# A change to a kernel

A Trainium2 kernel in raw Bass. Each change is traced through the code before it is run; then its result is given, and at the end why.

## The inputs

From the reference program:

~~~python
D_MODEL = 1024
BATCH = 1
SEQ = 256
DEPTH = 1
D_MIX = D_MODEL
ATTN_HEADS = 8
HEAD_DIM = 64
D_ATTN = ATTN_HEADS * HEAD_DIM
CONV_GROUPS = 8
D_CONV = D_MIX - D_ATTN
CONV_WIDTH = 3
IDX_HEADS = 8
IDX_DIM = 64
MAX_TOPK = 256
Q_BLOCK = 128
PEER_HEADS = 8
PEER_KEYS = 128
PEER_EXPERTS = PEER_KEYS * PEER_KEYS
PEER_HALF = 128
PEER_QDIM = 2 * PEER_HALF
PEER_TOPK = 16
EPS = 1e-6
SPLITS = [D_ATTN, D_ATTN, D_ATTN, D_CONV, D_CONV, D_CONV, IDX_HEADS * IDX_DIM, IDX_DIM, IDX_HEADS]
D_IN = sum(SPLITS)
DEPTH_2 = 2
N_Q_HEADS = 8
N_KV_HEADS = 2
ATTN_WIDTH = N_Q_HEADS * HEAD_DIM
KV_WIDTH = N_KV_HEADS * HEAD_DIM
WINDOW = 128
ATTN_BLOCK = 128
GMLP_GROUPS = 4
GMLP_GROUP_DIM = 128
GMLP_WIDTH = GMLP_GROUPS * GMLP_GROUP_DIM
CHUNK = 128
SPLITS_2 = (ATTN_WIDTH, KV_WIDTH, KV_WIDTH, ATTN_WIDTH,
          GMLP_WIDTH, GMLP_WIDTH, GMLP_WIDTH, D_MODEL, D_MODEL)
IN_WIDTH = sum(SPLITS_2)
ALPHA = (2 * DEPTH_2) ** 0.25
BETA = (8 * DEPTH_2) ** -0.25
LN_EPS = 1e-5
def setup_inputs(seed=0):
    out = dict(first_inputs(seed))
    for name, value in second_inputs(seed + 1).items():
        if name != "x":
            out[name + "_2"] = value
    return out
def setup_inputs(seed=0):
    import zlib
    import numpy as np
    out = dict(_drawn_inputs(seed))
    spreads = {}
    factors = {'norm2_w': 3.552,
     'q_norm_w': 8.0,
     'k_norm_w': 8.0,
     'conv_b': 8.0,
     'attn_out_norm_w': 4.049,
     'conv_out_norm_w': 4.512,
     'b_in_2': 8.0,
     'attn_sinks_2': 58.396,
     'gmlp_ln_g_2': 64.0,
     'gmlp_ln_b_2': 64.0,
     'b_spatial_2': 29.177,
     'b_out_2': 3.041}
    for name, (base, spread) in spreads.items():
        noise = np.random.default_rng([zlib.crc32(name.encode()), seed]).standard_normal(out[name].shape)
        drawn = base * np.exp(spread * noise) if base else spread * noise
        out[name] = __import__('jax').numpy.asarray(drawn.astype(out[name].dtype))
    for name, factor in factors.items():
        out[name] = (out[name] * factor).astype(out[name].dtype)
    return out
~~~

## The kernel

This version passes the check below. Parts that the changes do not touch are left out, as marked.

~~~python
from collections import namedtuple
from contextlib import ExitStack
import concourse.bass as bass
from concourse import mybir
ALU = mybir.AluOpType
ACT = mybir.ActivationFunctionType
AX = mybir.AxisListType.X
F32 = mybir.dt.float32
F32R = mybir.dt.float32r
I32 = mybir.dt.int32
U32 = mybir.dt.uint32
P = 128
T = 256
NT = T // P
D = 1024
KC = D // P
HEADS, DH = 8, 64
HC = HEADS * DH // P
TOPK = 64
IDX_SCALE = (64 ** -0.5) * (8 ** -0.5)
ATT_SCALE = DH ** -0.5
EXPERT_HEADS, KEYS, PICKS = 8, 128, 16
LAYERS = 2
ALPHA = (2 * LAYERS) ** 0.25
RMS_EPS, LN_EPS = 1e-6, 1e-5
LOW = -3.0e38
MASKED = -1.0e30
RING = 4
PRING = 4
WUNIT = KC * 256
WPIECE = KC * P
ADA_RING = 5
UNIT_0_AFTER = 12
ADA_TILES = 6 * D // P
ROWS = 8
U_LEAD = 3
ROUTE_AT = 8
N1W, N2W, B_ADA, CONV_W, CONV_B, ATT_W, CNV_W, Q_W, K_W, COLS = 0, 8, 16, 64, 76, 80, 84, 88, 89, 90
BQ, BK, BUG, BZG, BZA, BGA, BGG, BOUT, LNG, LNB, LCOLS = 0, 4, 5, 9, 13, 17, 25, 33, 41, 49, 57
RV, RVG, RSP, LROWS = 0, 128, 640, 1152
def halves(name, n=512, chunks=KC, width=256):
    return [(name, at, min(width, n - at), chunks) for at in range(0, n, width)]
# ... lines 43 to 46 left out
MIX_UNITS = len(UNITS_1)
def queries_of(h):
    return ("wq", h * 2 * KEYS, 2 * KEYS, KC)
def keys_of(h):
    return ("sub", h * 2 * KEYS, 4 * KEYS, 1)
PARKED = (2, 3, 4)
# ... lines 53 to 58 left out
def pieces(units):
    out, place = [], 0
    for n, (name, at, width, chunks) in enumerate(units):
        for j in range(width // P):
            out.append(Piece(n, j * P, chunks, place))
            place += 1
        place += name == "idx"
    return out, -(-place // PRING) * PRING
ADA_AFTER = {3: range(16, 21), 6: (21, 22), 7: (23, 24), 8: (25, 26), 9: (27, 28), 18: range(29, 34), 22: range(40, 48)}
ADA_AFTER_PARKED = range(34, 40)
# ... lines 69 to 74 left out
def ada_column(n):
    return n if n >= 2 * KC else n // 2 + (KC if n % 2 == 0 else 0)
def starts(units):
    at = [0]
    for _, _, width, chunks in units:
        at.append(at[-1] + width * chunks)
    return at
AT_1, AT_2 = starts(ALL_UNITS_1), starts(UNITS_2)
SHARED = 6
EARLY_HEADS = 6
ROUTE_STEPS = 24
LAYER_STEPS = 32
assert N2 % RING == 0
def head1(h):
    return 2 * (h % 4) + h // 4
class Chain:
    def __init__(self, eng, sem, spare=None):
        self.eng, self.sem, self.base, self.n, self.spare = eng, sem, 0, 0, spare
    def mark(self, ins):
        self.n += 1
        ins.then_inc(self.sem, 1)
    def wait(self, back=0):
        self.eng.wait_ge(self.sem, self.base + self.n - back)
        if self.spare is not None:
            self.eng.sem_inc(self.spare)
    def link(self, ins):
        self.mark(ins)
        self.wait()
    def enter(self, i, per):
        self.start = self.base + self.n
        self.base, self.n, self.per = i * per + self.start, 0, per
    def leave(self, trips):
        assert self.n == self.per, (self.n, self.per)
        self.base, self.n, self.spare = self.start + trips * self.per, 0, None
def build(nc, a, out):
    ctx = ExitStack()
    with ctx:
        def sb(name, shape, dt=F32):
            return ctx.enter_context(nc.sbuf_tensor(name, shape, dt))
        def sem(name):
            return ctx.enter_context(nc.semaphore(name))
# ... lines 116 to 121 left out
        xT = sb("xT", [P, KC, T])
        hT = sb("hT", [P, KC, T])
        work = sb("work", [P, 8192])
        wsT = sb("wsT", [P, LAYERS * 4, P])
# ... lines 126 to 148 left out
            def __init__(self, ap, at=0):
                self.ap, self.at = ap, at
            def take(self, n):
                self.at += n
                assert self.at <= self.ap.shape[1]
                return self.ap[:, self.at - n:self.at]
# ... lines 155 to 162 left out
        parked = [flat[:, (ROWS + 2 * k) * D:(ROWS + 2 * k + 2) * D] for k in range(len(PARKED))]
# ... lines 164 to 219 left out
        ya2T = qT
        sga = hT
        w4 = Area(work[:, :])
        xb = w4.take(KC * T).rearrange("p (c t) -> p c t", t=T)
        res = w4.take(KC * T).rearrange("p (c t) -> p c t", t=T)
        bias8 = w4.take(HEADS * T).rearrange("p (h k) -> p h k", k=T)
        sq2 = pt2[:, 0:KC * T].rearrange("p (c t) -> p c t", t=T)
        lnv = w4.take(LAYERS * 2 * 512).rearrange("p (l k f) -> p l k f", l=LAYERS, k=2)
        distance = rstd[:, :].bitcast(I32)
        def full(ap):
            return ap.bitcast(F32)
        pj = ctx.enter_context(nc.psum_tensor("pj", [P, 2, 512], F32))
        aux = ctx.enter_context(nc.psum_tensor("aux", [P, 6, 512], F32))
        h2_tok = [pj[:, :, :].rearrange("p b n -> p (b n)"), aux[:, 0:2, :].rearrange("p b n -> p (b n)")]
        x_loaded, c_loaded, cols_loaded, par_loaded = sem("x_loaded"), sem("c_loaded"), sem("cols_loaded"), sem("par_loaded")
        w_loaded = [sem(f"w_loaded{s}") for s in range(RING)]
        parked_loaded = [sem(f"parked_loaded{k}") for k in range(len(PARKED))]
        ada_loaded = [sem(f"ada_loaded{s}") for s in range(ADA_RING)]
        ada_used = sem("ada_used")
        pool_chain, dve_chain, act_chain = sem("pool_chain"), sem("dve_chain"), sem("act_chain")
        pool_spare, dve_spare, sp_spare = sem("pool_spare"), sem("dve_spare"), sem("sp_spare")
        const_ready = sem("const_ready")
        c_silu = sem("c_silu")
        squares = sem("squares")
        sums = sem("sums")
        h_weighted, rstd_ready, mod_ready = sem("h_weighted"), sem("rstd_ready"), sem("mod_ready")
        std_ready = sem("std_ready")
        h_ready = sem("h_ready")
        h_scaled = sem("h_scaled")
        proj = sem("proj")
        w_hi = {"a": sem("w_hi_act"), "p": sem("w_hi_pool")}
        w_lo = {"d": sem("w_lo_dve"), "p": sem("w_lo_pool")}
        h_split, mix_hi, mix_split = sem("h_split"), sem("mix_hi"), sem("mix_split")
        xh_ready, x_split = sem("xh_ready"), sem("x_split")
        y_hi, y_split, merged_hi, merged_split = sem("y_hi"), sem("y_split"), sem("merged_hi"), sem("merged_split")
        taken_act, taken_dve = sem("taken_act"), sem("taken_dve")
        idx_raw, idx_relu, idx_score, idx_causal, keep_ready = (
            sem("idx_raw"), sem("idx_relu"), sem("idx_score"), sem("idx_causal"), sem("keep_ready"))
        qk_sq, qk_sum, qk_std, qk_ready = sem("qk_sq"), sem("qk_sum"), sem("qk_std"), sem("qk_ready")
        u_ready, conv_y, conv_sq, conv_sum, conv_std, conv_done = (
            sem("u_ready"), sem("conv_y"), sem("conv_sq"), sem("conv_sum"), sem("conv_std"), sem("conv_done"))
        def at(l, per, k):
            return k if l is None else l * per + k
        names = ("logits", "negmax", "probs", "p_turned", "p_out", "summed", "y_ready",
                 "y_sq", "y_std", "y_turned", "y_done", "sink_in", "sink_exp")
        att1 = {s: sem(f"att1_{s}") for s in names}
        att2 = {s: sem(f"att2_{s}") for s in names}
        queries, queries_out = sem("queries"), sem("queries_out")
        expert_scores, scores_out = sem("expert_scores"), sem("scores_out")
        late_loaded = sem("late_loaded")
        h2_turned = sem("h2_turned")
        s_taken, routed, gate_exp, dots_act, diag_ready = (
            sem("s_taken"), sem("routed"), sem("gate_exp"), sem("dots_act"), sem("diag_ready"))
        u_loaded = [sem(f"u_loaded{s}") for s in range(ROWS)]
        v_loaded = [sem(f"v_loaded{s}") for s in range(ROWS)]
        u_used, v_used = sem("u_used"), sem("v_used")
        peer_out, peer_turned, x_ready = sem("peer_out"), sem("peer_turned"), sem("x_ready")
        bias_iota, bias_lin, bias_ready = sem("bias_iota"), sem("bias_lin"), sem("bias_ready")
        vn_ready, vn_std, vn_stat = sem("vn_ready"), sem("vn_std"), sem("vn_stat")
        mixed, yg_ready, gated = sem("mixed"), sem("yg_ready"), sem("gated")
        xb_ready = sem("xb_ready")
        means, centred, centred_sq, variances, ln_std, ln_scaled = (
            sem("means"), sem("centred"), sem("centred_sq"), sem("variances"), sem("ln_std"), sem("ln_scaled"))
        stored = sem("stored")
        BANKS_1 = [2] * 2 + [1] * 2 + [2] * 4 + [1] * NT + [2] * 6 + [2] * 4
        BANKS_2 = [2] * 2 + [1] * 2 + [1] * NT + [2] * 6 + [2] * 8 + [2] * 12
        OWN_1 = ["a"] * (4 + 2 + 4 + 4 + NT + 4 + 4 + 4) + ["d"] * 8
        OWN_2 = ["a"] * (4 + 1 + 1 + NT + 4 + 4 + 4 + 8 + 8) + ["d"] * 24
        M1, M2 = len(OWN_1), len(OWN_2)
        assert len(BANKS_1) % 2 == 0 and len(BANKS_2) % 2 == 0
        def seats(banks):
            out, m = [], 0
            for b, n in enumerate(banks):
                out += [(b, j, m, m + n) for j in range(n)]
                m += n
            return out
        SEATS_1, SEATS_2 = seats(BANKS_1), seats(BANKS_2)
        assert len(SEATS_1) == M1 and len(SEATS_2) == M2
        def chunk_out(m, l=None, width=T):
            b, j, _, _ = (SEATS_1 if l is None else SEATS_2)[m]
            return pj[:, b % 2, j * T:j * T + width]
        def chunk_wait(eng, m, l=None):
            if l is None:
                eng.wait_ge(proj, SEATS_1[m][3])
            else:
                eng.wait_ge(proj, l * M2 + (M1 + SEATS_2[m][3]))
        def done(units, token_major):
            n, out = 0, []
            for name, at, width, _ in units:
                for j in range(width // P):
                    if name not in token_major:
                        n += 1
                        out.append(n)
                    else:
                        n += NT if at and j == 0 else 0
                        out.append(n if at else n + 1)
                n += name == "idx"
            return out
        DONE_1 = done(UNITS_1[:MIX_UNITS], ("v",))
        DONE_2 = done(UNITS_2, ("vg",))
        assert DONE_1[-1] == M1 and DONE_2[-1] == M2
        A1, D1 = OWN_1.count("a"), OWN_1.count("d")
        A2, D2 = OWN_2.count("a"), OWN_2.count("d")
        def bank_free(pe, m, l=None):
            own, at_ = (OWN_1, SEATS_1) if l is None else (OWN_2, SEATS_2)
            b, j, first, _ = at_[m]
            if j == 0 and b >= 2:
                last = at_[first - 1][2]
                who = own[last - 1]
                n = own[:last].count(who)
                taken_ = {"a": taken_act, "d": taken_dve}[who]
                if l is None:
                    pe.wait_ge(taken_, n)
                else:
                    pe.wait_ge(taken_, l * {"a": A2, "d": D2}[who] + {"a": A1, "d": D1}[who] + n)
        def w_wait(eng, n, l=None):
            if l is None:
                eng.wait_ge(w_loaded[n % RING], 16 * (n // RING + 1))
            else:
                eng.wait_ge(w_loaded[(N1 + n) % RING], l * (16 * N2 // RING) + 16 * ((N1 + n) // RING + 1))
        def w_slot(n, l=None):
            _, _, width, chunks = (UNITS_1 if l is None else UNITS_2)[n]
            s = n % RING if l is None else (N1 + n) % RING
            return wring[:, s, 0:chunks * width].rearrange("p (k n) -> p k n", n=width)
        def parts(n, l=None):
            piece = (PIECES_1 if l is None else PIECES_2)[n]
            return [z[:, piece.place % PRING, 0:piece.chunks * P].rearrange("p (k n) -> p k n", n=P) for z in (whi, wlo)]
        def part_pairs(n):
            def at_(k, l):
                s = (PIECES_1 if l is None else PIECES_2)[n].place % PRING
                return [z[:, s:s + 2, k * P:(k + 1) * P] for z in (whi, wlo)]
            return at_
        def piece_of_unit(n, l=None):
            piece = (PIECES_1 if l is None else PIECES_2)[n]
            return w_slot(piece.unit, l)[:, :, piece.column:piece.column + P]
        def split_hi(eng, n, l=None):
# ... lines 356 to 359 left out
            if before:
                if l is None:
                    eng.wait_ge(proj, DONE_1[before[-1]])
                else:
                    eng.wait_ge(proj, l * M2 + (M1 + DONE_2[before[-1]]))
            elif l is not None:
                last = [k for k, z in enumerate(plan) if z.place <= plan[n].place - PRING + span][-1]
                eng.wait_ge(proj, l * M2 + (M1 + DONE_2[last] - M2))
            if l is None or HI_2[n] == "a":
                nc.scalar.copy(parts(n, l)[0], piece_of_unit(n, l)).then_inc(w_hi["a"], 1)
# ... lines 370 to 372 left out
        def split_lo(eng, who, n, l=None):
            assert (LO_1 if l is None else LO_2)[n] == who
            if l is None:
                eng.wait_ge(w_hi["a"], n + 1)
            else:
                by = HI_2[n]
                eng.wait_ge(w_hi[by], l * HI_2.count(by) + ((len(LO_1) if by == "a" else 0) + HI_2[:n + 1].count(by)))
            hi, lo = parts(n, l)
            eng.tensor_tensor(lo, piece_of_unit(n, l), full(hi), ALU.subtract).then_inc(w_lo[who], 1)
        def split_wait(eng, n, l=None):
            if l is None:
                eng.wait_ge(w_lo[LO_1[n]], LO_1[:n + 1].count(LO_1[n]))
            else:
                who = LO_2[n]
                eng.wait_ge(w_lo[who], l * LO_2.count(who) + (LO_1.count(who) + LO_2[:n + 1].count(who)))
        def last_piece(u, plan):
            return max(n for n, z in enumerate(plan) if z.unit == u)
        def q1(h, t):
            return qn[64 * (h // 4):64 * (h // 4) + 64, h % 4, t * P:(t + 1) * P]
        def k1(h, s):
            return kn[64 * (h // 4):64 * (h // 4) + 64, h % 4, 0:s]
        def q2(h, t):
            return qT[64 * (h // 4):64 * (h // 4) + 64, h % 4, t * P:(t + 1) * P]
        def k2(h, s):
            return kT[64 * (h // 4):64 * (h // 4) + 64, 0:s]
        def probs(buf, t, h):
            s = (t + 1) * P
            return buf[t][:, h * s:(h + 1) * s]
        def probs_T(buf, t, s):
            return buf[t][:, s * HEADS * P:(s + 1) * HEADS * P].rearrange("p (h q) -> p h q", q=P)
        def logit_bank(t, h):
            return aux[:, h // 4, (h % 4) * P:(h % 4 + 1) * P] if t == 0 else \
                aux[:, 2 + h // 2, (h % 2) * T:(h % 2 + 1) * T]
        block = ctx.enter_context(nc.Block())
        @block.sync
        def _(sp):
            sp.dma_start(xT[:, :, :], a["xT"].rearrange("c p t -> p c t")).then_inc(x_loaded, 16)
            def load_ada(n):
                if n >= ADA_RING:
                    sp.wait_ge(ada_used, n - ADA_RING + 1)
                sp.dma_start(ada[:, n % ADA_RING, :], a["w_ada"][ada_column(n)]).then_inc(ada_loaded[n % ADA_RING], 16)
            def load_unit(n):
                sp.dma_start(wring[:, n % RING, 0:AT_1[n + 1] - AT_1[n]], a["w1"][:, AT_1[n]:AT_1[n + 1]]).then_inc(w_loaded[n % RING], 16)
# ... lines 416 to 419 left out
            for n, (name, at, width, chunks) in enumerate(UNITS_1):
                if n >= RING:
                    was = n - RING
                    if was < MIX_UNITS:
                        split_wait(sp, last_piece(was, PIECES_1))
                        if UNITS_1[was][0] == "idx":
                            sp.wait_ge(proj, DONE_1[last_piece(was, PIECES_1)] + 1)
                    elif UNITS_1[was][0] == "wq":
                        sp.wait_ge(queries, UNITS_1[was][1] // P + 2)
# ... lines 429 to 464 left out
        def _(pool):
# ... lines 466 to 484 left out
            for c in range(KC):
                pool.wait_ge(h_weighted, c + 1)
                pool.tensor_tensor(hT[:, c, :], hT[:, c, :], rstd[:, :], ALU.mult).then_inc(h_scaled, 1)
            for n in range(4, 10):
                split_lo(pool, "p", n)
# ... lines 490 to 503 left out
            def gather(which, par, i, j):
                table, at, loaded, used = (a["peer_u"], 0, u_loaded, u_used) if which == "u" else (a["peer_v"], ROWS, v_loaded, v_used)
                if which == "v" and j < 2 * len(PARKED):
                    pool.wait_ge(queries, 2 * PARKED[j // 2] + 2)
                pool.wait_ge(used, i * (2 * PICKS) + (par * PICKS + j + 1))
                pool.sem_inc(spare)
                pool.indirect_dma_start(
                    out=rows[:, at + j % ROWS, :], out_offset=None, in_=table,
                    in_offset=bass.IndirectOffsetOnAxis(ap=expert[par % 2][:, j:j + 1], axis=0)) \
                    .then_inc(loaded[j % ROWS], 16)
            def picked_rows(par, i, more=True):
                for j in range(ROWS):
                    gather("v", par, i, j)
                if more:
                    pool.wait_ge(routed, 2 * i + (par + 2))
                    pool.sem_inc(spare)
                for k in range(PICKS):
                    if more:
                        gather("u", par + 1, i, k)
                    if 0 <= k - U_LEAD + 1 < PICKS - ROWS:
                        gather("v", par, i, ROWS + k - U_LEAD + 1)
# ... lines 525 to 555 left out
        def _(act):
# ... lines 557 to 565 left out
            for c in range(KC):
                nc.scalar.activation(hT[:, c, :], xT[:, c, :], ACT.Copy, scale=cols[:, N1W + c:N1W + c + 1]).then_inc(h_weighted, 1)
            act.wait_ge(const_ready, 2)
            act.wait_ge(sums, 1)
            nc.scalar.activation(rstd[:, :], aux[:, 0, 0:T], ACT.Sqrt, bias=eps[:, 0:1], scale=1.0 / D).then_inc(std_ready, 1)
            rounded = [0]
            def round_to(n, l=None):
                for k in range(rounded[0], n):
                    if l is None or HI_2[k] == "a":
                        split_hi(act, k, l)
                rounded[0] = n
            for c in range(KC):
# ... lines 578 to 580 left out
                act.wait_ge(mod_ready, 2 * c + 2)
                for h in (xh, hT):
                    ins = nc.scalar.activation(h[:, c, :], hT[:, c, :], ACT.Identity, bias=mod[:, c:c + 1], scale=gain[:, c:c + 1])
                ins.then_inc(h_ready, 1)
            round_to(PRING)
# ... lines 586 to 590 left out
            def take(dst, func=ACT.Copy, l=None, width=T, sq_to=None, **kw):
                m = taken[0]
                taken[0] += 1
                chunk_wait(act, m, l)
                if sq_to is not None:
                    nc.scalar.activation(sq_to, chunk_out(m, l, width), ACT.Square).then_inc(qk_sq, 1)
                nc.scalar.activation(dst, chunk_out(m, l, width), func, **kw).then_inc(taken_act, 1)
            for c in range(4):
                take(iqT[:, c, :])
# ... lines 600 to 616 left out
            def qk_root(n):
                for b in range(2):
                    act.wait_ge(qk_sum, 2 * n + b + 1)
                    nc.scalar.activation(sq[:, 4 * n + 2 * b:4 * n + 2 * b + 2, :].rearrange("p c t -> p (c t)"),
                                         aux[:, 2 * n + b, :], ACT.Sqrt, bias=eps[:, 0:1], scale=1.0 / DH).then_inc(qk_std, 1)
# ... lines 622 to 630 left out
            def exps(s, buf, t, l=None):
                act.wait_ge(s["negmax"], at(l, NT, t + 1))
                for h in range(HEADS):
                    nc.scalar.activation(probs(buf, t, h), probs(buf, t, h), ACT.Exp, bias=smax[:, t, h:h + 1],
                                         accum_out=ssum[:, t, h:h + 1]).then_inc(s["probs"], 1)
            def p_out(s, buf, t, l=None):
                for k in range(t + 1):
                    for hh in range(2):
                        b = 2 * t + 2 * k + hh
                        act.wait_ge(s["p_turned"], at(l, 6, b + 1))
                        nc.scalar.copy(probs_T(buf, t, k)[:, 4 * hh:4 * hh + 4, :].rearrange("p h q -> p (h q)"), aux[:, b, :]) \
                            .then_inc(s["p_out"], 1)
# ... lines 643 to 682 left out
            for c in range(KC):
                act.wait_ge(h_scaled, KC + c + 1)
                nc.scalar.activation(hT[:, c, :], hT[:, c, :], ACT.Identity, bias=mod[:, 3 * KC + c:3 * KC + c + 1]).then_inc(h_ready, 1)
            def next_head(g):
                nc.scalar.copy(s_cur[:, :, :].rearrange("p s k -> p (s k)"),
                               s_all[:, bass.ds(g, 1), :].rearrange("p o k -> p (o k)")).then_inc(s_taken, 1)
            def scored(lo, hi):
                for h in range(lo, hi):
                    for s in range(2):
                        act.wait_ge(queries, 2 * h + s + 1)
                        if h >= 2:
                            act.wait_ge(expert_scores, h - 1)
                        nc.scalar.copy(pq[:, h % 2, s, :], aux[:, 4 + s, 0:T]).then_inc(queries_out, 1)
                    act.wait_ge(expert_scores, h + 1)
                    nc.scalar.copy(s_all[:, h::EXPERT_HEADS, :], aux[:, h % 2, :].rearrange("p (n k) -> p n k", n=NT)).then_inc(scores_out, 1)
            def gate_exps(t, par, i, first=False, last=False):
                g = t * EXPERT_HEADS + par
                if first:
                    act.wait_ge(routed, 1)
                else:
                    act.wait_ge(diag_ready, 2 * i + g)
                nc.scalar.activation(gate, top, ACT.Exp, bias=negtop, accum_out=gate_sum).then_inc(gate_exp, 1)
                if not last:
                    next_head(2 * i + (g + 1))
            def gelus(t, par, i):
                g = t * EXPERT_HEADS + par
                act.wait_ge(u_used, i * (2 * PICKS) + ((g + 1) * PICKS + ROWS))
                nc.scalar.activation(act_dots, dots, ACT.Gelu_apprx_tanh).then_inc(dots_act, 1)
# ... lines 711 to 742 left out
            def input_hi(l):
                for c in range(KC):
                    act.wait_ge(x_ready, l * KC + (c + 1))
                    nc.scalar.copy(xh[:, c, :], xT[:, c, :]).then_inc(xh_ready, 1)
# ... lines 747 to 749 left out
                def col(n):
                    return lcol[:, bass.ds(l, 1), n:n + 1].rearrange("p o n -> p (o n)")
# ... lines 752 to 790 left out
                for c in range(KC - 2):
                    take(sgg[:, c, :], ACT.Sigmoid, l, bias=col(BGG + c))
                    if c % 2:
                        round_to(c + 35, l)
                act.wait_ge(att2["y_done"], l * NT + NT)
                chunk_wait(act, A2 - 1, l)
                for c in range(HC):
                    nc.scalar.copy(xh[:, c, :], ya2T[:, c, :]).then_inc(y_hi, 1)
                for c in range(KC - 2, KC):
                    take(sgg[:, c, :], ACT.Sigmoid, l, bias=col(BGG + c))
                round_to(44, l)
                act.wait_ge(yg_ready, l * NT + NT)
                for c in range(HC):
                    nc.scalar.copy(xh[:, HC + c, :], ug[:, c, :]).then_inc(y_hi, 1)
                for n in range(46, 52, 2):
                    round_to(n, l)
                for c in range(KC):
                    if c % 2 == 0:
                        round_to(52 + c, l)
                    if c < HC:
                        act.wait_ge(gated, l * KC + (c + 1))
                        nc.scalar.copy(xh[:, c, :], sga[:, c, :]).then_inc(merged_hi, 1)
                for c in range(HC, KC):
                    act.wait_ge(gated, l * KC + (c + 1))
                    nc.scalar.copy(xh[:, c, :], sga[:, c, :]).then_inc(merged_hi, 1)
                nc.scalar.activation(warm[:, :], eps[:, 0:1], ACT.Sqrt)
                round_to(60, l)
                round_to(62, l)
                for c in range(KC):
                    act.wait_ge(centred, l * KC + (c + 1))
                    nc.scalar.activation(sq2[:, c, :], res[:, c, :], ACT.Square).then_inc(centred_sq, 1)
                act.wait_ge(variances, l + 1)
                nc.scalar.activation(rstd[:, :], aux[:, 1, 0:T], ACT.Sqrt, bias=eps[:, 1:2]).then_inc(ln_std, 1)
                for c in range(KC):
                    act.wait_ge(ln_scaled, l * KC + (c + 1))
                    nc.scalar.activation(xT[:, c, :], res[:, c, :], ACT.Identity, bias=col(LNB + c)).then_inc(x_ready, 1)
                input_hi(l + 1)
        @block.tensor
        def _(pe):
            mm = nc.tensor.matmul
            chunk = [0]
            piece = [0]
            def next_pieces(n, l=None):
                first = piece[0]
                piece[0] += n
                for k in range(first, first + n):
                    split_wait(pe, k, l)
                return first
            def by_parts(o, w, x, start=True, stop=True):
                mm(o, w[0], x[0], start=start, stop=False)
                mm(o, w[0], x[1], start=False, stop=False)
                return mm(o, w[1], x[0], start=False, stop=stop)
            def input_parts(ready, count, at=0):
                seen = set()
                def chunk_parts(k):
                    if k not in seen:
                        pe.wait_ge(ready, count(k))
                        seen.add(k)
                    return xh[:, at + k, :], xl[:, at + k, :]
                return chunk_parts
            def whole(x, n, l=None):
                for _ in range(n):
                    hi, lo = parts(next_pieces(1, l), l)
                    chunks = hi.shape[1]
                    m = chunk[0]
                    chunk[0] += 1
                    bank_free(pe, m, l)
                    for k in range(chunks):
                        ins = by_parts(chunk_out(m, l), (hi[:, k, :], lo[:, k, :]), x(k), k == 0, k == chunks - 1)
                    ins.then_inc(proj, 1)
            def token_major(x, bias=None, l=None):
                m = chunk[0]
                chunk[0] += NT
                for half in range(2):
                    w = part_pairs(next_pieces(2, l))
                    for t in range(NT):
                        if half == 0:
                            bank_free(pe, m + t, l)
                        o = chunk_out(m + t, l, 512)[:, half * 256:half * 256 + 256]
                        for k in range(KC):
                            ins = by_parts(o.rearrange("p (s n) -> p s n", s=2), [z[:, t * P:(t + 1) * P] for z in x(k)], w(k, l),
                                           k == 0, k == KC - 1 and bias is None)
                        if bias is not None:
                            ins = mm(o, ones[0:1, :], bias(half * 256, 256), start=False, stop=True)
                        if half == 1:
                            ins.then_inc(proj, 1)
            pe.wait_ge(const_ready, 7)
            for c in range(KC):
                pe.wait_ge(squares, c + 1)
                ins = mm(aux[:, 0, 0:T], ones[:, :], sq[:, c, :], start=(c == 0), stop=(c == KC - 1))
            ins.then_inc(sums, 1)
            h_in = input_parts(h_split, lambda k: k + 1)
            whole(h_in, 4)
            whole(h_in, 1)
            m = chunk[0]
            chunk[0] += 1
            bank_free(pe, m)
            w = w_slot(2)
            w_wait(pe, 2)
            for t in range(NT):
                for k in range(KC):
                    ins = mm(chunk_out(m)[:, t * HEADS:(t + 1) * HEADS], hT[:, k, t * P:(t + 1) * P], w[:, k, P:P + HEADS],
                             start=(k == 0), stop=(k == KC - 1))
            ins.then_inc(proj, 1)
            pe.wait_ge(taken_act, 5)
            for t in range(NT):
                for h in range(HEADS):
                    r = slice(64 * (h // 4), 64 * (h // 4) + 64)
                    ins = mm(logit_bank(t, h), iqT[r, h % 4, t * P:(t + 1) * P], ikT[r, 0:(t + 1) * P], start=True, stop=True)
                    if h % (4 >> t) == (4 >> t) - 1:
                        ins.then_inc(idx_raw, 1)
            whole(h_in, 4)
            whole(h_in, 4)
            def qk_sums(n):
                pe.wait_ge(qk_sq, 4 * n + 4)
                pe.wait_ge(idx_relu, 2 + 2 * n)
                for b in range(2):
                    mm(aux[:, 2 * n + b, :], blk[:, :], sq[:, 4 * n + 2 * b:4 * n + 2 * b + 2, :].rearrange("p c t -> p (c t)"),
                       start=True, stop=True).then_inc(qk_sum, 1)
            qk_sums(0)
            token_major(h_in)
            qk_sums(1)
            whole(h_in, 4)
            def logits(s, q, k, l=None):
                for t in range(NT):
                    for h in range(HEADS):
                        ins = mm(logit_bank(t, h), q(h, t), k(h, (t + 1) * P), start=True, stop=True)
                        if h % (4 >> t) == (4 >> t) - 1:
                            ins.then_inc(s["logits"], 1)
            def turn_p(s, buf, l=None):
                for t in range(NT):
                    pe.wait_ge(s["probs"], at(l, NT * HEADS, (t + 1) * HEADS))
                    for k in range(t + 1):
                        for h in range(HEADS):
                            b = 2 * t + 2 * k + h // 4
                            ins = nc.tensor.transpose(aux[:, b, (h % 4) * P:(h % 4 + 1) * P], probs(buf, t, h)[:, k * P:(k + 1) * P], ident[:, :])
                            if h % 4 == 3:
                                ins.then_inc(s["p_turned"], 1)
            def sum_v(s, buf, v, l=None):
                for t in range(NT):
                    pe.wait_ge(s["p_out"], at(l, 6, 2 if t == 0 else 6))
                    for h in range(HEADS):
                        for k in range(t + 1):
                            ins = mm(aux[:, t, h * DH:(h + 1) * DH], probs_T(buf, t, k)[:, h, :], v(h, k), start=(k == 0), stop=(k == t))
                    ins.then_inc(s["summed"], 1)
            def turn_y(s, y, l=None):
                for t in range(NT):
                    pe.wait_ge(s["y_ready"], at(l, NT, t + 1))
                    for c in range(HC):
                        ins = nc.tensor.transpose(aux[:, 2 + t, c * P:(c + 1) * P], y[:, t, c * P:(c + 1) * P], ident[:, :])
                    ins.then_inc(s["y_turned"], 1)
            pe.wait_ge(qk_ready, 2)
            pe.wait_ge(idx_relu, 6)
            pe.wait_ge(qk_std, 4)
            logits(att1, q1, k1)
            whole(h_in, 4)
            whole(h_in, 4)
            turn_p(att1, p_buf)
            sum_v(att1, pt_buf, lambda h, k: v1[:, k, head1(h) * DH:(head1(h) + 1) * DH])
            for c in range(HC):
                pe.wait_ge(conv_sq, c + 1)
                ins = mm(aux[:, 4, 0:T], ones[:, :], sq[:, c, :], start=(c == 0), stop=(c == HC - 1))
            ins.then_inc(conv_sum, 1)
            turn_y(att1, ytok)
            whole(input_parts(mix_split, lambda k: max(k + 1 + NT - HC, NT)), KC)
            for c in range(KC):
                pe.wait_ge(squares, KC + c + 1)
                ins = mm(aux[:, 5, 0:T], ones[:, :], sq[:, c, :], start=(c == 0), stop=(c == KC - 1))
            ins.then_inc(sums, 1)
            pe.wait_ge(h_ready, 2 * KC)
            def turn_h2(t):
                for c in range(KC):
                    ins = nc.tensor.transpose(h2_tok[t][:, c * P:(c + 1) * P], hT[:, c, t * P:(t + 1) * P], ident[:, :])
                ins.then_inc(h2_turned, 1)
            def score_heads(lo, hi):
                for h in range(lo, hi):
# ... lines 967 to 974 left out
                    for s in range(2):
                        if h:
                            pe.wait_ge(queries_out, 2 * h + s - 1)
                        for k in range(KC):
                            ins = mm(aux[:, 4 + s, 0:T], w[:, k, s * P:(s + 1) * P], hT[:, k, :], start=(k == 0), stop=(k == KC - 1))
                        ins.then_inc(queries, 1)
                    if h % 2 == 0:
# ... lines 982 to 987 left out
                    for t in range(NT):
                        for s in range(2):
                            ins = mm(aux[:, h % 2, (2 * t + s) * KEYS:(2 * t + s + 1) * KEYS], pq[:, h % 2, s, t * P:(t + 1) * P],
                                     sub[0][:, 0, (2 * (h % 2) + s) * KEYS:(2 * (h % 2) + s + 1) * KEYS], start=True, stop=True)
                    ins.then_inc(expert_scores, 1)
            def zero_sums(t):
                for b in range(2):
                    mm(aux[:, 2 + 2 * t + b, :], zeros[:, :], hT[:, 0:2, :].rearrange("p c t -> p (c t)"),
                       start=True, stop=False, skip_group_check=True)
            def sum_rows(t, par, i, picks=PICKS):
                g = t * EXPERT_HEADS + par
                pe.wait_ge(diag_ready, 2 * i + (g + 1))
                for j in range(picks):
                    pe.wait_ge(v_loaded[j % ROWS], i * 64 + 16 * (2 * g + j // ROWS + 1))
                    for b in range(2):
                        ins = mm(aux[:, 2 + 2 * t + b, :], diag[:, j, :], rows[:, ROWS + j % ROWS, b * 512:(b + 1) * 512],
                                 start=False, stop=False, skip_group_check=True)
                    ins.then_inc(v_used, 1)
            def turn_sums(t):
                for b in range(2):
                    pe.wait_ge(peer_out, 2 * t + b + 1)
                    for c in range(4):
                        ins = nc.tensor.transpose(h2_tok[t][:, (4 * b + c) * P:(4 * b + c + 1) * P],
                                                  peer_tok[:, (4 * b + c) * P:(4 * b + c + 1) * P], ident[:, :])
                    ins.then_inc(peer_turned, 1)
# ... lines 1013 to 1033 left out
            with pe.Fori(0, LAYERS) as l:
                chunk[0], piece[0] = 0, 0
                pe.wait_ge(const_ready, 10)
                def bias_row(n, width):
                    return brow[:, bass.ds(l, 1), n:n + width].rearrange("o l n -> o (l n)")
                x = input_parts(x_split, lambda k: l * KC + (k + 1))
                whole(x, 4, l)
                whole(x, 1, l)
                pe.wait_ge(late_loaded, 32)
                hi, lo = parts(next_pieces(1, l), l)
                m = chunk[0]
                chunk[0] += 1
                bank_free(pe, m, l)
                for t in range(NT):
                    ts = slice(t * P, (t + 1) * P)
                    for k in range(KC):
                        by_parts(chunk_out(m, l)[:, ts], [z[:, ts] for z in x(k)], (hi[:, k, :], lo[:, k, :]), k == 0, False)
                    ins = mm(chunk_out(m, l)[:, ts], ones[0:1, :], bias_row(RV, P), start=False, stop=True)
                ins.then_inc(proj, 1)
                token_major(x, lambda at, n: bias_row(RVG + at, n), l)
                pe.wait_ge(taken_act, l * A2 + (A1 + 6))
                logits(att2, q2, k2, l)
                whole(x, 4, l)
                whole(x, 4, l)
                turn_p(att2, p2_buf, l)
                whole(x, 4, l)
                sum_v(att2, pt2_buf, lambda h, k: v2[:, k, (h // 4) * DH:(h // 4 + 1) * DH], l)
                whole(x, 8, l)
                turn_y(att2, ytok2, l)
                for t in range(NT):
                    pe.wait_ge(vn_ready, l * NT + (t + 1))
                    for g in range(4):
                        o = aux[:, 4 + t, g * P:(g + 1) * P]
                        mm(o, vg[:, t, g * P:(g + 1) * P], wsT[:, bass.ds(l * 4 + g, 1), :].rearrange("p o t -> p (o t)"), start=True, stop=False)
                        ins = mm(o, ones[0:1, :], bias_row(RSP + g * P, P), start=False, stop=True)
                    ins.then_inc(mixed, 1)
                whole(x, 8, l)
                whole(input_parts(y_split, lambda k: l * 2 * HC + (k + 1)), KC, l)
                whole(input_parts(y_split, lambda k: l * 2 * HC + (HC + k + 1), HC), KC, l)
                merged = input_parts(merged_split, lambda k: l * KC + (k + 1))
                for c in range(0, KC + 2, 2):
                    if c < KC:
                        whole(merged, 2, l)
                    for k in range(max(c - 2, 0), c):
                        pe.wait_ge(taken_dve, l * D2 + (D1 + 2 * KC + k + 1))
                        ins = mm(aux[:, 0, 0:T], mean[:, :], res[:, k, :], start=(k == 0), stop=(k == KC - 1))
                ins.then_inc(means, 1)
                for c in range(KC):
                    pe.wait_ge(centred_sq, l * KC + (c + 1))
                    ins = mm(aux[:, 1, 0:T], mean[:, :], sq2[:, c, :], start=(c == 0), stop=(c == KC - 1))
                ins.then_inc(variances, 1)
        @block.vector
        def _(dve):
# ... lines 1087 to 1089 left out
            def ada_dots(lo, hi):
                for n in range(lo, hi):
                    dve.wait_ge(ada_loaded[n % ADA_RING], 16 * (n // ADA_RING + 1))
                    tile = ada[:, n % ADA_RING, :]
                    v.tensor_tensor_reduce(tile, tile, cbc, 1.0, 0.0, ALU.mult, ALU.add,
                                           mod[:, ada_column(n):ada_column(n) + 1]).then_inc(ada_used, 1)
            def ada_bias(lo, hi):
                dve.wait_ge(ada_used, hi)
                chain.link(v.tensor_tensor(mod[:, lo:hi], mod[:, lo:hi], cols[:, B_ADA + lo:B_ADA + hi], ALU.add))
            def ada_tiles(lo, hi):
                ada_dots(lo, hi)
                ada_bias(lo, hi)
            def part(n):
                return mod[:, n * KC:(n + 1) * KC]
            def norm(n, weight, scale):
                chain.link(v.tensor_scalar(gain[:, :], part(scale), 1.0, None, ALU.add))
                chain.link(v.tensor_tensor(gain[:, :], gain[:, :], cols[:, weight:weight + KC], ALU.mult))
                dve.wait_ge(std_ready, n + 1)
                chain.link(v.reciprocal(rstd[:, :], rstd[:, :]))
                for c in range(KC):
                    v.scalar_tensor_tensor(hT[:, c, :], xT[:, c, :], gain[:, c:c + 1], rstd[:, :], ALU.mult, ALU.mult).then_inc(h_scaled, 1)
            dve.wait_ge(c_silu, 1)
            dve.wait_ge(cols_loaded, 16)
            lowered = [0]
            def low_to(n, l=None):
                for k in range(lowered[0], n):
                    split_lo(dve, "d", k, l)
                lowered[0] = n
            def h_low(c):
                dve.wait_ge(h_ready, c + 1)
                v.tensor_tensor(xl[:, c, :], hT[:, c, :], full(xh[:, c, :]), ALU.subtract).then_inc(h_split, 1)
            dve.wait_ge(const_ready, 3)
            for c in range(KC):
# ... lines 1123 to 1171 left out
            def mask_logits(s, buf, bias, t, l=None):
                for h in range(HEADS):
                    dve.wait_ge(s["logits"], at(l, 6, 2 * t + h // (4 >> t) + 1))
                    if l is not None:
                        dve.sem_inc(spare)
                    chain.mark(v.tensor_tensor_reduce(probs(buf, t, h), logit_bank(t, h), bias(t, h), ATT_SCALE, LOW,
                                                      ALU.add, ALU.max, smax[:, t, h:h + 1]))
                chain.wait()
# ... lines 1180 to 1187 left out
            def over_sums(s, y, t, l=None):
                chain.link(v.reciprocal(ssum[:, t, :], ssum[:, t, :]))
                dve.wait_ge(s["summed"], at(l, NT, t + 1))
                return v.tensor_tensor(y[:, t, :].rearrange("p (h d) -> p h d", d=DH),
                                       aux[:, t, :].rearrange("p (h d) -> p h d", d=DH),
                                       ssum[:, t, :].unsqueeze(2).broadcast_to([P, HEADS, DH]), ALU.mult)
# ... lines 1194 to 1233 left out
            for c in range(KC):
# ... lines 1235 to 1237 left out
                chunk_wait(dve, m)
                v.scalar_tensor_tensor(xT[:, c, :], chunk_out(m), mod[:, 2 * KC + c:2 * KC + c + 1], xT[:, c, :], ALU.mult, ALU.add) \
                    .then_inc(taken_dve, 1)
                ada_dots(late + c, late + c + 1)
# ... lines 1242 to 1245 left out
            def flat2(ap):
                return ap.rearrange("p s k -> p (s k)")
# ... lines 1248 to 1307 left out
            def join(t, b):
                dve.wait_ge(peer_turned, 2 * t + b + 1)
                for c in range(4 * b, 4 * b + 4):
                    x = xT[:, c, t * P:(t + 1) * P]
                    ins = v.scalar_tensor_tensor(x, h2_tok[t][:, c * P:(c + 1) * P], mod[:, 5 * KC + c:5 * KC + c + 1], x, ALU.mult, ALU.add)
                    if t:
                        ins.then_inc(x_ready, 1)
# ... lines 1315 to 1332 left out
            with dve.Fori(0, LAYERS) as l:
                chain.enter(l, LAYER_STEPS)
                chain.spare = spare
                def taken(n):
                    dve.wait_ge(taken_act, l * A2 + (A1 + n))
                def col(n):
                    return lcol[:, bass.ds(l, 1), n:n + 1].rearrange("p o n -> p (o n)")
                lowered[0] = 1
                def merged_low(c):
                    dve.wait_ge(merged_hi, l * KC + (c + 1))
                    v.tensor_tensor(xl[:, c, :], sga[:, c, :], full(xh[:, c, :]), ALU.subtract).then_inc(merged_split, 1)
# ... lines 1344 to 1394 left out
                for c in range(2 * KC):
                    m = A2 + c
                    chunk_wait(dve, m, l)
                    gate_ = (sga if c < KC else sgg)[:, c % KC, :]
                    v.tensor_tensor(gate_, chunk_out(m, l), gate_, ALU.mult).then_inc(taken_dve, 1)
                    if c >= KC:
                        dve.wait_ge(taken_dve, l * D2 + (D1 + c + 1))
# ... lines 1402 to 1407 left out
                for c in range(KC):
# ... lines 1409 to 1412 left out
                    chunk_wait(dve, m, l)
                    v.scalar_tensor_tensor(res[:, c, :], chunk_out(m, l), col(BOUT + c), xb[:, c, :], ALU.add, ALU.add).then_inc(taken_dve, 1)
                dve.wait_ge(means, l + 1)
                for c in range(KC):
# ... lines 1417 to 1422 left out
def kernel(**inputs):
# ... lines 1424 to 1427 left out
    def units(plan, w):
        out = []
        for name, at, width, chunks in plan:
            z = w[name][:, at:at + width]
            out.append(z.reshape(chunks, P, width).transpose(1, 0, 2).reshape(P, chunks * width))
        return np.concatenate(out, 1)
    def col(z):
        return z.reshape(-1, P).T
# ... lines 1436 to 1442 left out
    def cut(z, n, width):
        return z[..., at2[n]:at2[n] + width]
# ... lines 1445 to 1470 left out
    for name, z in arrays.items():
        arrays[name] = z = np.ascontiguousarray(z)
        aps[name] = nc.dram_tensor("in_" + name, z.shape, mybir.dt.from_np(z.dtype), kind="ExternalInput").ap()
    out = nc.dram_tensor("out_T", (KC, P, T), F32, kind="ExternalOutput").ap()
    build(nc, aps, out)
    done = run_bass_kernel_spmd(nc, [{"in_" + n: z for n, z in arrays.items()}], core_ids=[0])
    return done.results[0]["out_T"].reshape(D, T).T.reshape(1, T, D)
~~~

## The check

Each version is built for the chip and then run in the instruction-level simulator with its race detector on. The run must end, and the outputs must be finite and agree with the reference within bounds. A version can fail by a data race, a semaphore race, a deadlock, NaN or inf, wrong values, a read of memory that it has not written, or a refusal by the build. The simulator fills memory that was never written with NaN and refuses most reads of bytes that still belong to an earlier tile.

## Change 1, to the kernel above

~~~diff
--- before.py
+++ after.py
@@ -848,7 +848,7 @@
                         seen.add(k)
                     return xh[:, at + k, :], xl[:, at + k, :]
                 return chunk_parts
-            def whole(x, n, l=None):
+            def whole(x, n, l=None, between=None, done=1):
                 for _ in range(n):
                     hi, lo = parts(next_pieces(1, l), l)
                     chunks = hi.shape[1]
@@ -857,7 +857,9 @@
                     bank_free(pe, m, l)
                     for k in range(chunks):
                         ins = by_parts(chunk_out(m, l), (hi[:, k, :], lo[:, k, :]), x(k), k == 0, k == chunks - 1)
-                    ins.then_inc(proj, 1)
+                        if between:
+                            between(k)
+                    ins.then_inc(proj, done)
             def token_major(x, bias=None, l=None):
                 m = chunk[0]
                 chunk[0] += NT
@@ -880,18 +882,19 @@
                 ins = mm(aux[:, 0, 0:T], ones[:, :], sq[:, c, :], start=(c == 0), stop=(c == KC - 1))
             ins.then_inc(sums, 1)
             h_in = input_parts(h_split, lambda k: k + 1)
-            whole(h_in, 4)
-            whole(h_in, 1)
-            m = chunk[0]
-            chunk[0] += 1
-            bank_free(pe, m)
+            whole(h_in, 3)
+            small = chunk[0] + 2
             w = w_slot(2)
             w_wait(pe, 2)
-            for t in range(NT):
-                for k in range(KC):
-                    ins = mm(chunk_out(m)[:, t * HEADS:(t + 1) * HEADS], hT[:, k, t * P:(t + 1) * P], w[:, k, P:P + HEADS],
-                             start=(k == 0), stop=(k == KC - 1))
-            ins.then_inc(proj, 1)
+            bank_free(pe, small)
+            def index_weights(step):
+                t = step // (KC // NT)
+                for k in range(NT * step - t * KC, NT * (step + 1) - t * KC):
+                    mm(chunk_out(small)[:, t * HEADS:(t + 1) * HEADS], hT[:, k, t * P:(t + 1) * P], w[:, k, P:P + HEADS],
+                       start=(k == 0), stop=(k == KC - 1))
+            whole(h_in, 1, between=index_weights)
+            whole(h_in, 1, done=2)
+            chunk[0] += 1
             pe.wait_ge(taken_act, 5)
             for t in range(NT):
                 for h in range(HEADS):
~~~

### Trace

1. The diff, hunk by hunk.
 - `whole` gains `between=None, done=1`.
 - Inside its chunk loop `between(k)` is called after each `by_parts`, and `proj` rises by `done` on the last matmul.
 - `whole(h_in, 4)`, `whole(h_in, 1)` and the index-weight block are replaced. The new order is `whole(h_in, 3)`, then `small = chunk[0] + 2`, `w_slot(2)`, `w_wait(pe, 2)` and `bank_free(pe, small)`. After these come the function `index_weights`, one `whole` with `between`, one `whole` with `done=2`, and `chunk[0] += 1`.
 - Touched: `pj` banks 0 and 1, `proj`, `taken_act`, `w_loaded[2]`, `hT`, and ring slot 2.

2. Seats. `BANKS_1 = [2] * 2 + [1] * 2 + [2] * 4 + ...`, and `seats` appends `(b, j, m, m + n)`.
 - Chunks 0 and 1 are (0,0,0,2) and (0,1,0,2), in pj bank 0.
 - Chunks 2 and 3 are (1,0,2,4) and (1,1,2,4), in pj bank 1, columns 0 to 255 and 256 to 511.
 - Chunk 4 is (2,0,4,5), in bank 0. Chunk 5 is (3,0,5,6), in bank 1 at column 0.
 - `OWN_1` begins with far more than six "a", so ACT takes all of these chunks.

3. Chunk numbers on the new path. `chunk` starts at 0. `whole(h_in, 3)` issues chunks 0, 1 and 2, leaving `chunk[0]` at 3, so `small` is 5. The `whole` with `between` issues chunk 3, and the one with `done=2` issues chunk 4. `chunk[0]` becomes 5, then 6 by the final increment. The old code also ended at 6 and gave the index weights number 5, so the numbering closes.

4. Does `index_weights` cover the right k values? `KC // NT` is 4.
 - Step 0: t is 0, range(0, 2). Step 3: t is 0, range(6, 8).
 - Step 4: t is 1, range(8 - 8, 10 - 8), which is 0 and 1. Step 7: range(6, 8).
 - Each t receives k from 0 to 7 once, with `start` at 0 and `stop` at 7. The arithmetic is sound for a `whole` with eight chunks.

5. Does the count on `proj` still agree? Old total after this part: 4 + 1 + 1 = 6. New total, if all of it runs: 3 + 1 + 2 = 6. ACT's wait for chunk 4 is `proj` at 5 and for chunk 5 it is 6. A jump from 4 to 6 satisfies both with the last matmul of chunk 4. The Trainium skill's TensorE page states that matmuls start and complete in program order, so the index matmuls placed ahead of that one would also be complete. The count closes.

6. Does `w_wait(pe, 2)` hold? It waits for `w_loaded[2]` at 16, the first load of slot 2. That load is among the first four of the ring (`if n >= RING` gates only later units), so it waits for no earlier user of its slot.

7. `bank_free(pe, small)`, with m = 5. Its lines: `b, j, first, _ = at_[m]` gives b = 3, j = 0, first = 5. The condition `j == 0 and b >= 2` holds. `last = at_[first - 1][2]` is the third field of seat 4, which is 4. `who = own[3]` is "a", and `n = own[:4].count("a")` is 4. PE therefore executes `pe.wait_ge(taken_act, 4)`.
 That wait asks that ACT has taken chunks 0 to 3. It protects bank 1, whose previous users are chunks 2 and 3.

8. Question: can `taken_act` reach 4 at this point of the PE queue? PE has issued only chunks 0, 1 and 2, each with `ins.then_inc(proj, done)` at `done` = 1. So `proj` is at most 3 when PE stands at the wait.
 - ACT side: `for c in range(4): take(iqT[:, c, :])`, each calling `chunk_wait(act, m, l)`, which is `eng.wait_ge(proj, SEATS_1[m][3])`.
 - Takes 0 and 1 need `proj` at 2. They pass, and `taken_act` becomes 2.
 - Take 2 needs `SEATS_1[2][3]`, which is 4. Here `proj` is 3, so ACT stops.
 - The fourth increment of `proj` comes from chunk 3, issued by the `whole` with `between`, behind the PE wait.

9. Could another increment open the cycle? In the printed code `taken_act` is raised only by `take`. `proj` is raised only by PE through `whole`, `token_major`, the old index block and the layer-loop value block, and the later ones stand behind the stalled wait. The deciding lines of ACT and PE here are printed. Some ACT lines are left out, but `take` counts chunks in order, and any take of chunk 2 or above needs `proj` at 4 or more. No other engine can raise `proj`, since the increment rides on matmuls.
 So PE waits for `taken_act` at 4 with the value at 2, and ACT waits for `proj` at 4 with the value at 3. The cycle does not depend on timing.

10. Was this wait safe before? The old block called `bank_free(pe, m)` after `whole(h_in, 4)` and `whole(h_in, 1)`. Chunk 3 had then been issued, so `proj` could reach 4 and ACT could finish its four takes. The change moved the same wait ahead of the producer of chunk 3.

11. Remaining place: the interleave itself. Chunk 3 would accumulate in bank 1, columns 256 to 511, while `index_weights` opens groups with `start` in the same bank. The PSUM page states that `first_mm` clears the written bits over the whole 2 KiB bank on the written quadrants. Step 0 and step 4 would therefore make the following matmuls of chunk 3 overwrite partial sums. The index columns 0 to 15 also lie inside chunk 2's columns. These are real value faults, but they stand behind the wait of step 7 and are never executed. Whether the builder objects to interleaved groups is not shown by the printed lines.

12. Weighing. The stall is certain on every schedule and comes before the first interleaved matmul. The overwritten sums rank second, since they are never reached. The forecast is a hang, with PE at `taken_act` 4 and ACT at `proj` 4, and the engines that depend on later `proj` values queued behind them.

Verdict before the run: it deadlocks (chance of passing: 2 in 100).

### Result

The version deadlocked.

~~~text
DeadlockException: Deadlock detected!
simulate(): machine quiescent with 21 timeline(s) still parked — deadlock:
  core 0 I-100: parked on SemWait { wait: SyncWait { sync_type: semaphore, id: 133, ant_name: Some("proj"), wait_mode: sem_ge_imm, wait_value: Some(6), wait_reg: None }, receive_overhead_ns: 0 }
  core 0 I-1596: parked on SemWait { wait: SyncWait { sync_type: semaphore, id: 133, ant_name: Some("proj"), wait_mode: sem_ge_imm, wait_value: Some(4), wait_reg: None }, receive_overhead_ns: 8 }
  core 0 I-2925: parked on SemWait { wait: SyncWait { sync_type: semaphore, id: 147, ant_name: Some("taken_act"), wait_mode: sem_ge_imm, wait_value: Some(4), wait_reg: None }, receive_overhead_ns: 12 }
  core 0 I-520: parked on SemWait { wait: SyncWait { sync_type: semaphore, id: 134, ant_name: Some("w_hi_act"), wait_mode: sem_ge_imm, wait_value: Some(7), wait_reg: None }, receive_overhead_ns: 35 }
[cut]
~~~

## Trying a fix

Step 8 found it: I-2925 is PE at `taken_act` 4, I-1596 ACT at `proj` 4. Chunk 3 must precede `bank_free`. Interleaving with chunk 4 instead also cures step 11's shared bank. `done=2` fires before `between(7)`, so the index group needs its own increment.

~~~diff
--- before.py
+++ after.py
@@ -849,5 +849,5 @@
                     return xh[:, at + k, :], xl[:, at + k, :]
                 return chunk_parts
-            def whole(x, n, l=None, between=None, done=1):
+            def whole(x, n, l=None, between=None):
                 for _ in range(n):
                     hi, lo = parts(next_pieces(1, l), l)
@@ -860,5 +860,5 @@
                         if between:
                             between(k)
-                    ins.then_inc(proj, done)
+                    ins.then_inc(proj, 1)
             def token_major(x, bias=None, l=None):
                 m = chunk[0]
@@ -883,6 +883,6 @@
             ins.then_inc(sums, 1)
             h_in = input_parts(h_split, lambda k: k + 1)
-            whole(h_in, 3)
-            small = chunk[0] + 2
+            whole(h_in, 4)
+            small = chunk[0] + 1
             w = w_slot(2)
             w_wait(pe, 2)
@@ -891,8 +891,9 @@
                 t = step // (KC // NT)
                 for k in range(NT * step - t * KC, NT * (step + 1) - t * KC):
-                    mm(chunk_out(small)[:, t * HEADS:(t + 1) * HEADS], hT[:, k, t * P:(t + 1) * P], w[:, k, P:P + HEADS],
-                       start=(k == 0), stop=(k == KC - 1))
+                    ins = mm(chunk_out(small)[:, t * HEADS:(t + 1) * HEADS], hT[:, k, t * P:(t + 1) * P], w[:, k, P:P + HEADS],
+                             start=(k == 0), stop=(k == KC - 1))
+                if step == KC - 1:
+                    ins.then_inc(proj, 1)
             whole(h_in, 1, between=index_weights)
-            whole(h_in, 1, done=2)
             chunk[0] += 1
             pe.wait_ge(taken_act, 5)
~~~

Four chunks now raise `proj` to 4, so ACT can finish takes 2 and 3 and `taken_act` reaches 4. Chunk 4 accumulates in bank 0 and the index weights in bank 1. `proj` becomes 5 at chunk 4's last matmul and 6 at the last index matmul; `chunk[0]` still ends at 6. The risk is a left-out ACT line before take 3 that needs `proj` at 5, since chunk 4 now waits for that take. This seems unlikely. Chance of passing: 88 in 100.

The patched version passed the check.

The run confirms that four chunks ahead of the wait let it pass, and the check finds no race; the patched version was not run on a chip. The patch cures the fault. It gives up the interleave with chunk 3, and chunk 4 now waits for ACT's take of chunk 3. "`done=2` fires before `between(7)`" fits only the move to chunk 4; in the failing version `done=2` followed every index matmul. No hunk was tested alone.

## Why change 1 failed

The deciding rule comes from the code: in one in-order queue a wait must not stand ahead of the work that its awaited count depends on, here chunk 3. Before the change, `whole(h_in, 4)` stood ahead of the same wait. A chip would hang too (not run); the Trainium skill's hang page lists unsatisfiable semaphore waits as a cause.

The trace in hindsight. The forecast was right, and steps 7 to 9 decided it. Step 11 is false in part: "The index columns 0 to 15 also lie inside chunk 2's columns. These are real value faults". The overlap is no fault, since the wait for `taken_act` at 4 includes the take of chunk 2. The clearing of chunk 3's bits in bank 1 is real by the PSUM page (not run). The patched version lacks it: chunk 3 ends before the index weights start in bank 1, and they alternate with chunk 4, which is in bank 0. Step 6 leaned on partly left-out load lines; the message settles it, as PE got past `w_wait(pe, 2)`.

To carry over. When a PSUM bank's free-wait is moved earlier in the PE queue, recount which chunks are already issued there and whether the consumer can reach the awaited count from those alone. When matmul groups are interleaved, check also that no group's `start` clears the written bits of a group still open in the same bank and quadrants, and that each increment rides on the last matmul of the work it announces or on a later one.
